# A change to a kernel

A Trainium2 kernel in Tile for eight cores. Each change is traced through the code before it is run; then its result is given, and at the end why.

## The inputs

From the reference program:

~~~python
D_MODEL = 2048
BATCH = 1
SEQ = 256
DEPTH = 2
RET_HEADS = 8
RET_QK_DIM = D_MODEL // 16
RET_V_DIM = 2 * RET_QK_DIM
RET_QK_WIDTH = RET_HEADS * RET_QK_DIM
RET_V_WIDTH = RET_HEADS * RET_V_DIM
RET_CHUNK = 128
RET_ROT_BASE = 10000.0
SWA_HEAD_DIM = 64
SWA_Q_HEADS = D_MODEL // SWA_HEAD_DIM
SWA_KV_HEADS = 8
SWA_Q_WIDTH = SWA_Q_HEADS * SWA_HEAD_DIM
SWA_KV_WIDTH = SWA_KV_HEADS * SWA_HEAD_DIM
SWA_WINDOW = 128
SWA_BLOCK = 128
IN_SPLITS = (RET_QK_WIDTH, RET_QK_WIDTH, RET_V_WIDTH, RET_V_WIDTH,
             SWA_Q_WIDTH, SWA_KV_WIDTH, SWA_KV_WIDTH, SWA_Q_WIDTH,
             D_MODEL, D_MODEL)
IN_WIDTH = sum(IN_SPLITS)
EPS = 1e-6
kernel_name = "hybrid_retention_swa_sink_adaln"
_drawn_inputs = setup_float32
def setup_float32(seed: int = 0) -> dict:
    key = jax.random.key(0)
    ks = jax.random.split(key, 14)
    d = D_MODEL
    f32 = jnp.float32
    nrm = lambda k, shape: jax.random.normal(k, shape, f32)
    return {
        "x": nrm(ks[0], (BATCH, SEQ, d)),
        "c": nrm(ks[1], (BATCH, d)),
        "norm_w": 1.0 + 0.02 * nrm(ks[2], (DEPTH, d)),
        "ada_w": nrm(ks[3], (DEPTH, d, 3 * d)) * (0.5 * d ** -0.5),
        "ada_b": 0.01 * nrm(ks[4], (DEPTH, 3 * d)),
        "w_in": nrm(ks[5], (DEPTH, d, IN_WIDTH)) * (d ** -0.5),
        "ret_gn_w": 1.0 + 0.02 * nrm(ks[6], (DEPTH, RET_V_WIDTH)),
        "attn_sinks": nrm(ks[7], (DEPTH, SWA_Q_HEADS)),
        "w_ret_o": nrm(ks[8], (DEPTH, RET_V_WIDTH, d)) * (RET_V_WIDTH ** -0.5),
        "w_swa_o": nrm(ks[9], (DEPTH, SWA_Q_WIDTH, d)) * (SWA_Q_WIDTH ** -0.5),
        "w_out": nrm(ks[10], (DEPTH, d, d)) * (d ** -0.5),
        "final_norm_w": 1.0 + 0.02 * nrm(ks[11], (d,)),
    }
def setup_float32(seed=0):
    import zlib
    import numpy as np
    out = dict(_drawn_inputs(seed))
    spreads = {}
    factors = {'norm_w': 8.0, 'ada_b': 7.167, 'ret_gn_w': 8.0, 'attn_sinks': 8.0, 'final_norm_w': 2.909}
    for name, (base, spread) in spreads.items():
        noise = np.random.default_rng([zlib.crc32(name.encode()), seed]).standard_normal(out[name].shape)
        drawn = base * np.exp(spread * noise) if base else spread * noise
        out[name] = __import__('jax').numpy.asarray(drawn.astype(out[name].dtype))
    for name, factor in factors.items():
        out[name] = (out[name] * factor).astype(out[name].dtype)
    return out
def setup_inputs():
    return {k: jnp.asarray(v).astype(jnp.bfloat16) for k, v in setup_float32(0).items()}
~~~

## The kernel

This version passes the check below. Parts that the changes do not touch are left out, as marked.

~~~python
import numpy as np
import ml_dtypes
import concourse.bass as bass
from concourse import mybir
BF = mybir.dt.bfloat16
HF = mybir.dt.float16
F32 = mybir.dt.float32
ALU = mybir.AluOpType
ACT = mybir.ActivationFunctionType
AX = mybir.AxisListType
D = 2048
EPS = 1e-6
# ... lines 13 to 15 left out
def _tables():
    half = 64
    inv = 1.0 / (10000.0 ** np.linspace(0.0, 1.0, half, dtype=np.float32).astype(np.float64))
    pos = np.arange(256, dtype=np.float64)
    ang = inv[:, None] * pos[None, :]
    cos = np.concatenate([np.cos(ang), np.cos(ang)], 0).astype(np.float32)
    sin = np.concatenate([np.sin(ang), -np.sin(ang)], 0).astype(np.float32)
    rot = np.concatenate([cos, sin], 1)
    h = np.arange(8, dtype=np.float64)
    log_g = np.log1p(-np.exp2(-5.0 - h))
    m = np.arange(128)[:, None]
    n = np.arange(128)[None, :]
    dec = np.zeros((8, 128, 2, 128))
    for i in range(8):
        dec[i, :, 0] = np.exp(log_g[i] * (n + 128 - m))
        dec[i, :, 1] = np.where(n >= m, np.exp(log_g[i] * np.maximum(n - m, 0)), 0.0)
    dec = (dec * 128 ** -0.5 / 64).astype(np.float32).reshape(8 * 128, 256)
    q = np.arange(128)[:, None]
# ... lines 34 to 40 stand in the diff
    PS = bass.MemoryType.PSUM
    groups = [list(range(8))]
    out = outs[0]
    if len(out.shape) == 3:
        out = out[0]
    x = ins["x"][0]
    rot_np, dec_np, mask_np, ident_np = _tables()
    rot_d = nc.inline_tensor(rot_np, name="rot_tab")
# ... lines 49 to 56 stand in the diff
        tc.tile_pool(name="xch", bufs=1) as xp_,
        tc.tile_pool(name="wk", bufs=2) as kp,
        tc.tile_pool(name="psP", bufs=3, space=PS) as psP,
        tc.tile_pool(name="psA", bufs=4, space=PS) as psA,
        tc.tile_pool(name="psM", bufs=1, space=PS) as psM,
    ):
        hist = []
        def load(dst, src):
            i = nc.sync.dma_start(out=dst, in_=src)
            if len(hist) >= WINDOW:
                tc.add_manual_dep(
                    i.ins, hist[-WINDOW].ins.name,
                    mybir.DependencyInfo(mybir.DependencyClass.Sync, mybir.DependencyReason.DATA),
                    reason="load window")
            hist.append(i)
        def load_cols(dst, mat, col0, width, kper=None):
            v = mat.rearrange("(k p) n -> p k n", p=128)
            if kper is None:
                kper = max(1, min(16, 1024 // width))
            for k0 in range(0, 16, kper):
                load(dst[:, k0:k0 + kper, :], v[:, k0:k0 + kper, bass.ds(sp * width + col0, width)])
# ... lines 78 to 83 stand in the diff
            v = vec2d.rearrange("a (r p) -> a r p", p=128)
            for i in range(a):
                nc.scalar.dma_start(out=rows[r0 + 2 * i:r0 + 2 * i + 2, :], in_=v[i, bass.ds(ap_ * 2, 2), :])
        NW, GN, AB, FN = 16, 20, 24, 36
        vec_rows(AB, ins["ada_b"].rearrange("l (t n) -> (l t) n", t=3), 12)
        vec_rows(NW, ins["norm_w"], 4)
        nc.scalar.dma_start(out=xo[:], in_=x.rearrange("(h p) d -> p h d", p=128)[:, :, bass.ds(ap_ * 256, 256)])
        vec_rows(GN, ins["ret_gn_w"], 4)
        vec_rows(FN, ins["final_norm_w"].rearrange("(a n) -> a n", a=1), 2)
        sink_b = cp.tile([128, 2, 4], BF, name="sink_b")
        for l in range(2):
            nc.scalar.dma_start(out=sink_b[:, l, :], in_=ins["attn_sinks"][l:l + 1, bass.ds(ap_ * 4, 4)].broadcast_to([128, 4]))
        ada = ins["ada_w"]
        ada_t = {}
        def load_ada(l, part):
            t = wp.tile([128, 16, 256], BF, name="ada", tag="ada%d" % (part % 2))
            load_cols(t, ada[l], part * D, 256)
            ada_t[l, part] = t
        WA, WG, WM, WO, WS, WX = {}, {}, {}, {}, {}, {}
        def load_A(l):
            w = ins["w_in"][l]
            t = wp.tile([128, 16, 896], BF, name="wA")
            load_cols(t[:, :, 0:128], w, 0, 128)
            load_cols(t[:, :, 128:256], w, 1024, 128)
            load_cols(t[:, :, 256:512], w, 6144, 256)
            load_cols(t[:, :, 512:576], w, 8192, 64)
            load_cols(t[:, :, 576:640], w, 8704, 64)
            load_cols(t[:, :, 640:896], w, 2048, 256)
            WA[l] = t
        def load_G(l):
            w = ins["w_in"][l]
            t = wp.tile([128, 16, 512], BF, name="wG")
            load_cols(t[:, :, 0:256], w, 4096, 256)
            load_cols(t[:, :, 256:512], w, 9216, 256)
            WG[l] = t
        def load_M(l):
            w = ins["w_in"][l]
            t = wp.tile([128, 16, 512], BF, name="wM")
            load_cols(t[:, :, 0:256], w, 11264, 256)
            load_cols(t[:, :, 256:512], w, 13312, 256)
            WM[l] = t
        def load_O(l):
            for dct, nm in ((WO, "w_ret_o"), (WS, "w_swa_o")):
                t = wp.tile([128, 16, 256], BF, name=nm)
                load_cols(t, ins[nm][l], 0, 256)
                dct[l] = t
        def load_X(l):
            t = wp.tile([128, 16, 256], BF, name="wX")
            load_cols(t, ins["w_out"][l], 0, 256)
            WX[l] = t
# ... lines 134 to 141 stand in the diff
        dec = cp.tile([128, 2, 128], F32, name="dec")
        nc.sync.dma_start(out=dec[:], in_=dec_d[bass.ds(sp * 128, 128), :].rearrange("p (a n) -> p a n", a=2))
# ... lines 144 to 167 stand in the diff
        nc.vector.memset(ones_b[:], 1.0)
        sink = cp.tile([128, 2, 4], F32, name="sink")
        nc.vector.tensor_copy(sink[:], sink_b[:])
        kz = []
        for l in range(2):
            t = cp.tile([128, 2, 256], HF, name="kz%d" % l)
            nc.vector.memset(t[:], 0.0)
            kz.append(t)
        crow = cp.tile([64, 128], F32, name="crow")
        nc.scalar.activation(crow[0:16, :], rows[0:16, :], ACT.Tanh, scale=0.5)
        nc.vector.scalar_tensor_tensor(crow[0:16, :], crow[0:16, :], 1.0, rows[0:16, :], ALU.add, ALU.mult)
        chl = cp.tile([64, 128], BF, name="chl")
        nc.vector.memset(chl[:], 0.0)
        nc.vector.tensor_scalar(crow[0:16, :], crow[0:16, :], 0.5, None, ALU.mult)
        nc.vector.tensor_copy(chl[0:16, :], crow[0:16, :])
        nc.vector.tensor_tensor(chl[32:48, :], crow[0:16, :], chl[0:16, :], ALU.subtract)
        ps_c = psM.tile([128, 64], BF, name="ps_c", tag="m")
        nc.tensor.transpose(ps_c[:], chl[:], ident[0:64, 0:64])
        cact = cp.tile([128, 16, 2], BF, name="cact")
        nc.vector.tensor_copy(cact[:].rearrange("p k t -> p t k"), ps_c[:].rearrange("p (t k) -> p t k", t=2)[:, :, 0:16])
        ps_v = psM.tile([128, 64], BF, name="ps_v", tag="m")
# ... lines 189 to 209 stand in the diff
                sem_i[0] += 1
                inc = cc.remote_dma_broadcast_einops(dst, src, remote_sem=s, repeat=pat)
                cc.wait_inc(s, inc, acquire=[dst])
            P3 = "R p c -> S p R c"
            P4 = "R p a c -> S p R a c"
            def matvec(l, part):
                ps = psM.tile([128, 2, 2], F32, name="ps_mod", tag="m")
                t = ada_t[l, part]
                for j in range(2):
                    for k in range(16):
                        nc.tensor.matmul(ps[:, j, :], lhsT=t[:, k, j * 128:(j + 1) * 128], rhs=cact[:, k, :],
                                         start=k == 0, stop=k == 15)
                r = kp.tile([128, 2], F32, name="modr")
                nc.vector.tensor_reduce(r[:], ps[:], AX.X, ALU.add)
                return r
            def bias(l, part):
# ... lines 226 to 242 stand in the diff
                t = cp.tile([128, 2], F32, name="gth%d" % l)
# ... lines 244 to 249 stand in the diff
                sq = kp.tile([128, 2, 128], HF, name="sq")
                nc.scalar.activation(sq[:], xT[l][:, :, hs], ACT.Square)
                ps = psM.tile([128, 1], F32, name="ps_ss", tag="m")
                for j in range(2):
                    nc.tensor.matmul(ps[:], lhsT=sq[:, j, :], rhs=ones_b[:], start=j == 0, stop=j == 1)
                pay = sX[l][h]
                nc.vector.tensor_copy(pay[:, 256:258].bitcast(F32), ps[:])
                if l < 2:
                    for j in range(2):
                        nc.scalar.activation(pay[:, j * 128:(j + 1) * 128], xT[l][:, j, hs], ACT.Copy, scale=scw[l][:, j:j + 1])
                else:
                    fx = kp.tile([128, 2, 128], HF, name="fx", tag="b256")
                    for j in range(2):
                        nc.vector.tensor_scalar(fx[:, j, :], xT[l][:, j, hs], vecs[:, FN + j:FN + j + 1], None, ALU.mult)
                    pt = psA.tile([128, 256], HF, name="pt_f", tag="a")
                    for j in range(2):
                        nc.tensor.transpose(pt[:, j * 128:(j + 1) * 128], fx[:, j, :], ident_h[:])
                    nc.scalar.copy(pay[:, 0:256], pt[:])
                gather(rX[l][h][:].bitcast(F32), pay[:].bitcast(F32), P3)
            ctx = {}
            def stats(l, h):
                r = rX[l][h]
                ms = kp.tile([128, 1], F32, name="ms")
                nc.vector.tensor_reduce(ms[:], r[:, :, 256:258].bitcast(F32).rearrange("p a b -> p (a b)"), AX.X, ALU.add)
                nc.vector.tensor_scalar(ms[:], ms[:], 1.0 / D, EPS, ALU.mult, ALU.add)
                rn = kp.tile([128, 1], F32, name="rn")
                nc.gpsimd.tensor_tensor(rn[:], ms[:], nhalf[:], ALU.pow)
                return ms, rn
            def recv_x(l, h):
                ms, rn = stats(l, h)
                hr = kp.tile([128, 1], F32, name="hr")
                nc.vector.tensor_scalar(hr[:], rn[:], 0.5, None, ALU.mult)
                sd = kp.tile([128, 1], F32, name="sd")
                nc.vector.tensor_tensor(sd[:], ms[:], rn[:], ALU.mult)
                dg = kp.tile([128, 2, 128], F32, name="dg")
                nc.vector.tensor_scalar(dg[:, 0, :], ident_f[:], sd[:], None, ALU.mult)
                nc.vector.tensor_scalar(dg[:, 1, :], ident_f[:], rn[:], None, ALU.mult)
                ps = psM.tile([128, 2, 128], F32, name="ps_bc", tag="m")
                nc.tensor.matmul(ps[:], lhsT=ones_f[:], rhs=dg[:], start=True, stop=True)
                bc = kp.tile([128, 2, 128], F32, name="bc")
                nc.scalar.copy(bc[:], ps[:])
                sbc, rbc = bc[:, 0, :], bc[:, 1, :]
                v = kp.tile([128, 16, 128], HF, name="v", tag="v")
                for k in range(16):
                    nc.vector.scalar_tensor_tensor(
                        v[:, k, :], sbc, rS[l][:, k // 2, (k % 2):(k % 2) + 1],
                        rX[l][h][:, k // 2, (k % 2) * 128:(k % 2) * 128 + 128], ALU.mult, ALU.add)
                rr = kp.tile([128, 2, 128], F32, name="rr")
# ... lines 298 to 356 stand in the diff
                n = h + 1
                ps = psA.tile([128, 2, 128], F32, name="ps_s", tag="a")
                for i in range(n):
# ... lines 360 to 365 stand in the diff
                bn = kp.tile([128, 6], F32, name="bn")
                nc.vector.bn_stats(bn[:], pr[:])
                mv = kp.tile([128, 2], F32, name="mv")
                nc.vector.bn_aggr(mv[:], bn[:])
                g = kp.tile([128, 1], F32, name="g")
                nc.vector.tensor_scalar(g[:], mv[:, 1:2], EPS / 4096, None, ALU.add)
                nc.gpsimd.tensor_tensor(g[:], g[:], nhalf[:], ALU.pow)
                nc.vector.tensor_tensor(g[:], g[:], c["hr"][:], ALU.mult)
                rg = kp.tile([128, 256], F32, name="rg", tag="f256")
# ... lines 375 to 380 stand in the diff
                for j in range(2):
                    o = GN + 2 * l + j
                    nc.scalar.activation(sR[l][h][:, j, :], pt[:, j, :], ACT.Copy, scale=vecs[:, o:o + 1])
                gather(rR[l][h][:], sR[l][h][:], P4)
            def att_swa(l, h):
                c = ctx[l, h]
                nk = 128 * (h + 1)
                k0 = 256 - nk
                mx = kp.tile([128, 4], F32, name="mx")
                pss = []
                for p in range(2):
# ... lines 392 to 398 stand in the diff
                nc.vector.tensor_tensor(mx[:], mx[:], sink[:, l, :], ALU.max)
                nc.vector.tensor_scalar(nm[:], mx[:], -1.0, None, ALU.mult)
                es = kp.tile([128, 4], F32, name="es")
                nc.vector.tensor_tensor(es[:], sink[:, l, :], nm[:], ALU.add)
                nc.scalar.activation(es[:], es[:], ACT.Exp)
                den = kp.tile([128, 4], F32, name="den")
                pb = kp.tile([128, 4, 256], HF, name="pb")
                for hd in range(4):
                    nc.scalar.activation(pb[:, hd, 0:nk], pss[hd // 2][:, hd % 2, 0:nk], ACT.Exp, bias=nm[:, hd:hd + 1],
                                         accum_out=den[:, hd:hd + 1])
# ... lines 409 to 422 stand in the diff
                        nc.tensor.matmul(po[:, hd, :], lhsT=pT[:, hd, b, :], rhs=ctx[l, b]["vv"][:, 0:64], start=b == 0, stop=b == nb - 1)
                ao = kp.tile([128, 4, 64], F32, name="ao", tag="f256")
# ... lines 425 to 435 stand in the diff
                for i, (w, r) in enumerate(((WO[l], rR[l][h]), (WS[l], rA[l][h]))):
                    for t in range(2):
# ... lines 438 to 443 stand in the diff
                gather(rM[l][h][:], sM[l][h][:], P4)
            def wout(l, h):
                hs = slice(h * 128, (h + 1) * 128)
                pw = psP.tile([128, 2, 128], F32, name="pw", tag="p")
                for t in range(2):
# ... lines 449 to 491 stand in the diff
                nc.vector.tensor_scalar(ot[:, 0:4], rX[2][h][:, 0:4, 0:256], rn[:], None, ALU.mult)
                nc.scalar.activation(ot[:, 4:8], rX[2][h][:, 4:8, 0:256], ACT.Copy, scale=rn[:])
                nc.sync.dma_start(out=out[h * 128:(h + 1) * 128, :], in_=ot[:].rearrange("p a b -> p (a b)"))
~~~

## The check

Each version is built for the chip and then run in the instruction-level simulator with its race detector on. The run must end, and the outputs must be finite and agree with the reference within bounds. A version can fail by a data race, a semaphore race, a deadlock, NaN or inf, wrong values, a read of memory that it has not written, or a refusal by the build. The simulator fills memory that was never written with NaN and refuses most reads of bytes that still belong to an earlier tile. Tile gives a tile its slot at its first write; tiles of one tag take their slots in the order in which the code first writes them, while other ready work may be reordered; a deadlock over slots is found when the kernel is built.

## Change 1, to the kernel above

~~~diff
--- before.py
+++ after.py
@@ -34,7 +34,7 @@
     k = np.arange(256)[None, :]
     dist = q + 128 - k
     mask = np.where((dist >= 0) & (dist < 128), 0.0, -1e30).astype(ml_dtypes.bfloat16)
-    ident = np.eye(128, dtype=np.float32)
+    ident = np.eye(128).astype(ml_dtypes.bfloat16)
     return rot, dec, mask, ident
 def kernel(tc, ins, outs):
     nc = tc.nc
@@ -49,8 +49,6 @@
     dec_d = nc.inline_tensor(dec_np, name="dec_tab")
     mask_d = nc.inline_tensor(mask_np, name="mask_tab")
     ident_d = nc.inline_tensor(ident_np, name="ident_tab")
-    sp = nc.sync.partition_id()
-    ap_ = nc.scalar.partition_id()
     with (
         tc.tile_pool(name="wt", bufs=1) as wp,
         tc.tile_pool(name="cst", bufs=1) as cp,
@@ -78,6 +76,15 @@
         rows = cp.tile([64, 128], BF, name="rows")
         nc.vector.memset(rows[:], 0.0)
         nc.scalar.dma_start(out=rows[0:16, :], in_=ins["c"].rearrange("a (k p) -> (a k) p", p=128))
+        ident = cp.tile([128, 128], BF, name="ident")
+        nc.sync.dma_start(out=ident[:], in_=ident_d[:, :])
+        xn = wp.tile([128, 2, 2048], BF, name="xn", tag="w_swa_o")
+        xv = x.rearrange("(h p) d -> p h d", p=128)
+        for h in range(2):
+            for q in range(2):
+                load(xn[:, h, q * 1024:(q + 1) * 1024], xv[:, h, q * 1024:(q + 1) * 1024])
+        sp = nc.sync.partition_id()
+        ap_ = nc.scalar.partition_id()
         xo = cp.tile([128, 2, 256], BF, name="xo")
         def vec_rows(r0, vec2d, n_rows):
             a = vec2d.shape[0]
@@ -134,8 +141,6 @@
         SH, SC, GT = 0, 1, 2
         load_ada(0, SC)
         load_ada(0, SH)
-        ident_f = cp.tile([128, 128], F32, name="ident_f")
-        nc.sync.dma_start(out=ident_f[:], in_=ident_d[:, :])
         rot = cp.tile([128, 512], F32, name="rot")
         nc.sync.dma_start(out=rot[:], in_=rot_d[:, :])
         load_A(0)
@@ -144,24 +149,30 @@
         mask = cp.tile([128, 256], BF, name="mask")
         nc.sync.dma_start(out=mask[:], in_=mask_d[:, :])
         load_G(0)
-        load_M(0)
-        load_O(0)
-        load_ada(0, GT)
-        load_X(0)
-        load_ada(1, SC)
-        load_ada(1, SH)
-        load_A(1)
-        load_G(1)
-        load_M(1)
-        load_O(1)
-        load_ada(1, GT)
-        load_X(1)
-        ident = cp.tile([128, 128], BF, name="ident")
-        nc.vector.tensor_copy(ident[:], ident_f[:])
+        t0 = wp.tile([128, 16, 256], F32, name="t0", tag="wM")
+        u0 = wp.tile([128, 16, 256], HF, name="u0", tag="ada1")
+        junk = wp.tile([128, 2048], BF, name="junk", tag="wX")
+        def late_loads():
+            load_M(0)
+            load_O(0)
+            load_ada(0, GT)
+            load_X(0)
+            load_ada(1, SC)
+            load_ada(1, SH)
+            load_A(1)
+            load_G(1)
+            load_M(1)
+            load_O(1)
+            load_ada(1, GT)
+            load_X(1)
+        ident_f = cp.tile([128, 128], F32, name="ident_f")
+        nc.vector.tensor_copy(ident_f[:], ident[:])
         ident_h = cp.tile([128, 128], HF, name="ident_h")
-        nc.vector.tensor_copy(ident_h[:], ident_f[:])
+        nc.vector.tensor_copy(ident_h[:], ident[:])
         ones_f = cp.tile([128, 128], F32, name="ones_f")
         nc.vector.memset(ones_f[:], 1.0)
+        half_f = cp.tile([128, 1], F32, name="half_f")
+        nc.vector.memset(half_f[:], 0.5)
         nhalf = cp.tile([128, 1], F32, name="nhalf")
         nc.vector.memset(nhalf[:], -0.5)
         ones_b = cp.tile([128, 1], HF, name="ones_b")
@@ -189,21 +200,21 @@
         nc.tensor.transpose(ps_v[:], rows[:], ident[0:64, 0:64])
         vecs = cp.tile([128, 64], F32, name="vecs")
         nc.vector.tensor_copy(vecs[:], ps_v[:])
-        rX = [[xp_.tile([128, 8, 258], HF, name="rX%d%d" % (l, h)) for h in range(2)] for l in range(2)]
+        rX = [[xp_.tile([128, 8, 258], HF, name="rX%d%d" % (l, h)) for h in range(2)] for l in range(1)]
         rR = [[xp_.tile([128, 8, 2, 128], HF, name="rR%d%d" % (l, h)) for h in range(2)] for l in range(1)]
         rA = [[xp_.tile([128, 8, 2, 128], HF, name="rA%d%d" % (l, h)) for h in range(2)] for l in range(1)]
         rM = [[xp_.tile([128, 8, 2, 128], HF, name="rM%d%d" % (l, h)) for h in range(2)] for l in range(1)]
-        rS = [xp_.tile([128, 8, 2], F32, name="rS%d" % l) for l in range(2)]
+        rS = [xp_.tile([128, 8, 4 - 2 * l], F32, name="rS%d" % l) for l in range(2)]
         sX = [[xp_.tile([128, 258], HF, name="sX%d%d" % (l, h)) for h in range(2)] for l in range(3)]
         sR = [[xp_.tile([128, 2, 128], HF, name="sR%d%d" % (l, h)) for h in range(2)] for l in range(1)] * 2
         sA = [[xp_.tile([128, 2, 128], HF, name="sA%d%d" % (l, h)) for h in range(2)] for l in range(1)] * 2
         sM = [[xp_.tile([128, 2, 128], HF, name="sM%d%d" % (l, h)) for h in range(2)] for l in range(1)] * 2
-        sS = [xp_.tile([128, 2], F32, name="sS%d" % l) for l in range(2)]
+        sS = [xp_.tile([128, 4 - 2 * l], F32, name="sS%d" % l) for l in range(2)]
         flat = lambda g: [t for r in g for t in (r if isinstance(r, list) else [r])]
         shared = [t[:] for t in flat(rX) + flat(rR) + flat(rA) + flat(rM) + rS]
-        rX.append(rX[0])
+        rX = rX * 3
         rR, rA, rM = rR * 2, rA * 2, rM * 2
-        with tc.collective(replica_groups=groups, shared_outs=shared, sems=6 + 12 + 2) as cc:
+        with tc.collective(replica_groups=groups, shared_outs=shared, sems=4 + 12 + 2) as cc:
             sem_i = [0]
             def gather(dst, src, pat):
                 s = cc.sems[sem_i[0]]
@@ -226,17 +237,17 @@
                 o = AB + (l * 3 + part) * 2
                 return vecs[:, o:o + 2]
             scw = {}
-            shall = {}
             gth = {}
             def mod_scale(l):
                 ps = matvec(l, SC)
                 t = cp.tile([128, 2], F32, name="scw%d" % l)
                 nc.vector.scalar_tensor_tensor(t[:], ps[:], 1.0, bias(l, SC), ALU.add, ALU.add)
-                nc.vector.tensor_tensor(t[:], t[:], vecs[:, NW + 2 * l:NW + 2 * l + 2], ALU.mult)
+                o = sS[l][:, 0:2] if l == 0 else t[:]
+                nc.vector.tensor_tensor(o, t[:], vecs[:, NW + 2 * l:NW + 2 * l + 2], ALU.mult)
                 scw[l] = t
             def mod_shift(l):
                 ps = matvec(l, SH)
-                nc.vector.tensor_tensor(sS[l][:], ps[:], bias(l, SH), ALU.add)
+                nc.vector.tensor_tensor(sS[l][:, 2 - 2 * l:4 - 2 * l], ps[:], bias(l, SH), ALU.add)
                 gather(rS[l][:], sS[l][:], P3)
             def mod_gate(l):
                 ps = matvec(l, GT)
@@ -244,6 +255,27 @@
                 nc.vector.tensor_tensor(t[:], ps[:], bias(l, GT), ALU.add)
                 nc.vector.tensor_scalar(t[:], t[:], 0.5, None, ALU.mult)
                 gth[l] = t
+            clock = [0.0]
+            bgs = []
+            def run(gen):
+                for dt in gen:
+                    clock[0] += dt
+                    for b in list(bgs):
+                        while b[1] <= clock[0]:
+                            try:
+                                b[1] = max(b[1], clock[0]) + next(b[0])
+                            except StopIteration:
+                                bgs.remove(b)
+                                break
+            def back(gen, delay=0.0):
+                bgs.append([gen, clock[0] + delay])
+            def flush():
+                while bgs:
+                    for b in list(bgs):
+                        try:
+                            next(b[0])
+                        except StopIteration:
+                            bgs.remove(b)
             xT = [cp.tile([128, 2, 256], F32, name="xT%d" % l) for l in range(3)]
             def send_x(l, h):
                 hs = slice(h * 128, (h + 1) * 128)
@@ -298,59 +330,97 @@
                 hs = slice(h * 128, (h + 1) * 128)
                 nc.vector.tensor_tensor(rr[:, 0, :], rot[:, hs], rbc, ALU.mult)
                 nc.vector.tensor_tensor(rr[:, 1, :], rot[:, 256 + h * 128:256 + (h + 1) * 128], rbc, ALU.mult)
-                ctx[l, h] = dict(v=v, rn=rn, hr=hr, rbc=rbc, rr=rr)
-            def proj_qv(l, h):
-                c = ctx[l, h]
-                v = c["v"]
+                ctx[l, h] = dict(v=lambda k, v=v: v[:, k, :], rn=rn, hr=hr, rbc=rbc, rr=(rr[:, 0, :], rr[:, 1, :]))
+            bc2 = lambda t: t.unsqueeze(1).broadcast_to([t.shape[0], 2, 128])
+            def proj_qv(l, order):
                 w = WA[l]
-                pq = psP.tile([128, 4, 128], F32, name="pq", tag="p")
-                for t in range(4):
+                for piece, h in order:
+                    c = ctx[l, h]
+                    v = c["v"]
+                    hs = slice(h * 128, (h + 1) * 128)
+                    rr, rbc = c["rr"], c["rbc"]
+                    if piece == 0:
+                        c["pq"] = psP.tile([128, 4, 128], F32, name="pq", tag="p")
+                    if piece == 4:
+                        c["pk"] = psP.tile([128, 512], F32, name="pk", tag="p")
+                    pq = c["pq"]
                     for k in range(16):
-                        nc.tensor.matmul(pq[:, t, :], lhsT=w[:, k, t * 128:(t + 1) * 128], rhs=v[:, k, :],
-                                         start=k == 0, stop=k == 15)
-                pk = psP.tile([128, 512], F32, name="pk", tag="p")
-                for k in range(16):
-                    nc.tensor.matmul(pk[:, 0:128], lhsT=w[:, k, 512:640], rhs=v[:, k, :], start=k == 0, stop=k == 15)
-                for k in range(16):
-                    nc.tensor.matmul(pk[:, 128:448], lhsT=v[:, k, :], rhs=w[:, k, 576:896], start=k == 0, stop=k == 15)
-                rr, rbc = c["rr"], c["rbc"]
-                a = kp.tile([128, 2, 128], F32, name="rot_a")
-                b = kp.tile([128, 2, 128], F32, name="rot_b")
-                bc2 = lambda t: t.unsqueeze(1).broadcast_to([t.shape[0], 2, 128])
-                nc.vector.tensor_tensor(a[:], pq[:, 0:2, :], bc2(rr[:, 0, :]), ALU.mult)
-                nc.vector.tensor_tensor(b[0:64], pq[64:128, 0:2, :], bc2(rr[64:128, 1, :]), ALU.mult)
-                nc.vector.tensor_tensor(b[64:128], pq[0:64, 0:2, :], bc2(rr[0:64, 1, :]), ALU.mult)
-                qk = cp.tile([128, 2, 128], HF, name="qk%d%d" % (l, h))
-                nc.vector.tensor_tensor(qk[:], a[:], b[:], ALU.add)
-                qs = kp.tile([128, 2, 128], HF, name="qs")
-                nc.vector.tensor_tensor(qs[:], pq[:, 2:4, :], bc2(rbc), ALU.mult)
-                hs = slice(h * 128, (h + 1) * 128)
-                nc.vector.scalar_tensor_tensor(kz[l][0:64, 0, hs], pk[0:64, 0:128], 0.125, rbc[0:64], ALU.mult, ALU.mult)
-                nc.vector.scalar_tensor_tensor(kz[l][64:128, 1, hs], pk[0:64, 0:128], 0.125, rbc[0:64], ALU.mult, ALU.mult)
-                vv = cp.tile([128, 320], HF, name="vv%d%d" % (l, h))
-                nc.scalar.activation(vv[:], pk[:, 128:448], ACT.Copy, scale=c["rn"][:])
-                c.update(qk=qk, qs=qs, vv=vv)
-            def proj_g(l, h):
-                c = ctx[l, h]
-                pg = psP.tile([128, 512], F32, name="pg", tag="p")
-                for k in range(16):
-                    nc.tensor.matmul(pg[:], lhsT=c["v"][:, k, :], rhs=WG[l][:, k, :], start=k == 0, stop=k == 15)
-                t = kp.tile([128, 512], F32, name="tg", tag="f512")
-                nc.scalar.activation(t[:], pg[:], ACT.Tanh, scale=c["hr"][:])
-                sg = kp.tile([128, 512], HF, name="sg")
-                nc.vector.scalar_tensor_tensor(sg[:], t[:], 1.0, pg[:], ALU.add, ALU.mult)
-                c["sg"] = sg
+                        if piece < 4:
+                            nc.tensor.matmul(pq[:, piece, :], lhsT=w[:, k, piece * 128:(piece + 1) * 128], rhs=v(k),
+                                             start=k == 0, stop=k == 15)
+                        elif piece == 4:
+                            nc.tensor.matmul(c["pk"][:, 0:128], lhsT=w[:, k, 512:640], rhs=v(k), start=k == 0, stop=k == 15)
+                        else:
+                            nc.tensor.matmul(c["pk"][:, 128:448], lhsT=v(k), rhs=w[:, k, 576:896], start=k == 0, stop=k == 15)
+                        if k % 4 == 3:
+                            yield 0.264 if piece < 5 else 0.66
+                    if piece == 1:
+                        a = kp.tile([128, 2, 128], F32, name="rot_a")
+                        b = kp.tile([128, 2, 128], F32, name="rot_b")
+                        nc.vector.tensor_tensor(a[:], pq[:, 0:2, :], bc2(rr[0]), ALU.mult)
+                        nc.vector.tensor_tensor(b[0:64], pq[64:128, 0:2, :], bc2(rr[1][64:128]), ALU.mult)
+                        nc.vector.tensor_tensor(b[64:128], pq[0:64, 0:2, :], bc2(rr[1][0:64]), ALU.mult)
+                        qk = cp.tile([128, 2, 128], HF, name="qk%d%d" % (l, h))
+                        nc.vector.tensor_tensor(qk[:], a[:], b[:], ALU.add)
+                        c["qk"] = qk
+                    elif piece == 3:
+                        if l == 0:
+                            hi = kp.tile([128, 2, 128], HF, name="qs")
+                            qs = kp.tile([128, 4, 128], HF, name="qhl", tag="sg")
+                            nc.scalar.copy(hi[:], pq[:, 2:4, :])
+                            for e in range(2):
+                                er = slice(e * 64, e * 64 + 64)
+                                nc.vector.tensor_copy(qs[0:64, e::2, :], hi[er])
+                                nc.vector.tensor_tensor(qs[64:128, e::2, :], pq[er, 2:4, :], hi[er], ALU.subtract)
+                        else:
+                            qs = kp.tile([128, 2, 128], HF, name="qs")
+                            nc.vector.tensor_tensor(qs[:], pq[:, 2:4, :], bc2(rbc), ALU.mult)
+                        c["qs"] = qs
+                    elif piece == 4:
+                        pk = c["pk"]
+                        if l == 0:
+                            nc.scalar.activation(kz[l][0:64, 0, hs], pk[0:64, 0:128], ACT.Copy, scale=0.125)
+                            nc.scalar.activation(kz[l][64:128, 0, hs], pk[0:64, 0:128], ACT.Copy, scale=0.125)
+                            nc.vector.scalar_tensor_tensor(kz[l][0:64, 1, hs], pk[0:64, 0:128], 0.125, kz[l][0:64, 0, hs], ALU.mult, ALU.subtract)
+                            nc.vector.tensor_copy(kz[l][64:128, 1, hs], kz[l][0:64, 1, hs])
+                        else:
+                            nc.vector.scalar_tensor_tensor(kz[l][0:64, 0, hs], pk[0:64, 0:128], 0.125, rbc[0:64], ALU.mult, ALU.mult)
+                            nc.vector.scalar_tensor_tensor(kz[l][64:128, 1, hs], pk[0:64, 0:128], 0.125, rbc[0:64], ALU.mult, ALU.mult)
+                    elif piece == 5:
+                        vv = cp.tile([128, 320], HF, name="vv%d%d" % (l, h))
+                        nc.scalar.activation(vv[:], c["pk"][:, 128:448], ACT.Copy, scale=c["rn"][:])
+                        c["vv"] = vv
+            def proj_g(l, order):
+                for g, h in order:
+                    c = ctx[l, h]
+                    if g == 0:
+                        c["pg"] = psP.tile([128, 512], F32, name="pg", tag="p")
+                        c["sg"] = kp.tile([128, 512], HF, name="sg")
+                    pg = c["pg"]
+                    cs = slice(g * 256, (g + 1) * 256)
+                    for k in range(16):
+                        nc.tensor.matmul(pg[:, cs], lhsT=c["v"](k), rhs=WG[l][:, k, cs], start=k == 0, stop=k == 15)
+                        if k % 4 == 3:
+                            yield 0.528
+                    t = kp.tile([128, 256], F32, name="tg", tag="f256")
+                    nc.scalar.activation(t[:], pg[:, cs], ACT.Tanh, scale=c["hr"][:])
+                    nc.vector.scalar_tensor_tensor(c["sg"][:, cs], t[:], 1.0, pg[:, cs], ALU.add, ALU.mult)
             def proj_m(l, h):
                 c = ctx[l, h]
                 pm = psP.tile([128, 4, 128], F32, name="pm", tag="p")
                 for t in range(4):
                     for k in range(16):
-                        nc.tensor.matmul(pm[:, t, :], lhsT=WM[l][:, k, t * 128:(t + 1) * 128], rhs=c["v"][:, k, :],
+                        nc.tensor.matmul(pm[:, t, :], lhsT=WM[l][:, k, t * 128:(t + 1) * 128], rhs=c["v"](k),
                                          start=k == 0, stop=k == 15)
-                z = kp.tile([128, 4, 128], F32, name="zm", tag="f512")
-                nc.vector.tensor_tensor(z[:], pm[:], c["rbc"].unsqueeze(1).broadcast_to([128, 4, 128]), ALU.mult)
+                        if k % 4 == 3:
+                            yield 0.264
                 tm = kp.tile([128, 4, 128], HF, name="tm")
-                nc.scalar.activation(tm[:], z[:], ACT.Tanh, scale=0.5)
+                if l == 0:
+                    nc.scalar.activation(tm[:], pm[:], ACT.Tanh, scale=0.5)
+                else:
+                    z = kp.tile([128, 4, 128], F32, name="zm", tag="f512")
+                    nc.vector.tensor_tensor(z[:], pm[:], c["rbc"].unsqueeze(1).broadcast_to([128, 4, 128]), ALU.mult)
+                    nc.scalar.activation(tm[:], z[:], ACT.Tanh, scale=0.5)
                 c["tm"] = tm
             def att_ret(l, h):
                 c = ctx[l, h]
@@ -360,6 +430,7 @@
                     nc.tensor.matmul(ps[:, 2 - n + i, :], lhsT=ctx[l, i]["qk"][:, 1, :], rhs=c["qk"][:, 0, :], start=True, stop=True)
                 st = kp.tile([128, 2, 128], HF, name="st")
                 nc.vector.tensor_tensor(st[:, 2 - n:, :], ps[:, 2 - n:, :], dec[:, 2 - n:, :], ALU.mult)
+                yield 0.9
                 pr = psA.tile([128, 256], F32, name="pr", tag="a")
                 for i in range(n):
                     nc.tensor.matmul(pr[:], lhsT=st[:, 2 - n + i, :], rhs=ctx[l, i]["vv"][:, 64:320], start=i == 0, stop=i == n - 1)
@@ -375,6 +446,7 @@
                 nc.vector.tensor_scalar(rg[:], pr[:], mv[:, 0:1], g[:], ALU.subtract, ALU.mult)
                 ro = kp.tile([128, 256], HF, name="ro", tag="b256")
                 nc.vector.tensor_tensor(ro[:], rg[:], c["sg"][:, 0:256], ALU.mult)
+                yield 3.0
                 pt = psA.tile([128, 2, 128], HF, name="pt_r", tag="a")
                 for j in range(2):
                     nc.tensor.transpose(pt[:, j, :], ro[:, j * 128:(j + 1) * 128], ident_h[:])
@@ -392,7 +464,13 @@
                     ps = psA.tile([128, 2, 256], F32, name="ps_w", tag="a")
                     nc.tensor.matmul(ps[:, :, 0:nk], lhsT=ident[:], rhs=mask[:, k0:].unsqueeze(1).broadcast_to([128, 2, nk]),
                                      start=True, stop=False)
-                    nc.tensor.matmul(ps[:, :, 0:nk], lhsT=c["qs"][:, p, :], rhs=kz[l][:, :, 0:nk], start=False, stop=True)
+                    if l == 0:
+                        for e in range(2):
+                            for i in range(2):
+                                nc.tensor.matmul(ps[:, e, 0:nk], lhsT=c["qs"][:, 2 * p + e, :], rhs=kz[l][:, i, 0:nk],
+                                                 start=False, stop=i == 1 and e == 1)
+                    else:
+                        nc.tensor.matmul(ps[:, :, 0:nk], lhsT=c["qs"][:, p, :], rhs=kz[l][:, :, 0:nk], start=False, stop=True)
                     nc.vector.tensor_reduce(mx[:, 2 * p:2 * p + 2], ps[:, :, 0:nk], AX.X, ALU.max)
                     pss.append(ps)
                 nm = kp.tile([128, 4], F32, name="nm")
@@ -409,14 +487,18 @@
                 nc.vector.tensor_tensor(den[:], den[:], es[:], ALU.add)
                 nc.vector.reciprocal(den[:], den[:])
                 nc.vector.tensor_scalar(den[:], den[:], c["hr"][:], None, ALU.mult)
+                yield 4.0
                 pt = psA.tile([128, 4, 2, 128], HF, name="pt_p", tag="a")
                 nb = h + 1
                 for hd in range(4):
                     for b in range(nb):
                         nc.tensor.transpose(pt[:, hd, b, :], pb[:, hd, b * 128:(b + 1) * 128], ident_h[:])
+                    if hd < 3:
+                        yield 0.4
                 pT = kp.tile([128, 4, 2, 128], HF, name="pT")
                 nc.vector.tensor_copy(pT[:, 0:2, 0:nb, :], pt[:, 0:2, 0:nb, :])
                 nc.scalar.copy(pT[:, 2:4, 0:nb, :], pt[:, 2:4, 0:nb, :])
+                yield 0.9
                 po = psA.tile([128, 4, 64], F32, name="po", tag="a")
                 for hd in range(4):
                     for b in range(nb):
@@ -425,11 +507,16 @@
                 nc.vector.tensor_tensor(ao[:], po[:], den[:].unsqueeze(2).broadcast_to([128, 4, 64]), ALU.mult)
                 ag = kp.tile([128, 256], HF, name="ag", tag="b256")
                 nc.vector.tensor_tensor(ag[:], ao[:].rearrange("p a b -> p (a b)"), c["sg"][:, 256:512], ALU.mult)
+                yield 1.2
                 pa = psA.tile([128, 2, 128], HF, name="pt_a", tag="a")
                 for j in range(2):
                     nc.tensor.transpose(pa[:, j, :], ag[:, j * 128:(j + 1) * 128], ident_h[:])
                 nc.scalar.copy(sA[l][h][:], pa[:])
                 gather(rA[l][h][:], sA[l][h][:], P4)
+            def att(l, h):
+                yield from att_ret(l, h)
+                yield 0.3
+                yield from att_swa(l, h)
             def oproj(l, h):
                 c = ctx[l, h]
                 po = psP.tile([128, 4, 128], F32, name="po2", tag="p")
@@ -438,6 +525,8 @@
                         for k in range(16):
                             nc.tensor.matmul(po[:, 2 * i + t, :], lhsT=w[:, k, t * 128:(t + 1) * 128], rhs=r[:, k // 2, k % 2, :],
                                              start=k == 0, stop=k == 15)
+                            if k % 4 == 3:
+                                yield 0.264
                 a = kp.tile([128, 4, 128], F32, name="mga", tag="f512")
                 nc.vector.scalar_tensor_tensor(a[:], c["tm"][:], 1.0, po[:], ALU.add, ALU.mult)
                 nc.vector.tensor_tensor(sM[l][h][:], a[:, 0:2, :], a[:, 2:4, :], ALU.add)
@@ -449,43 +538,79 @@
                     for k in range(16):
                         nc.tensor.matmul(pw[:, t, :], lhsT=WX[l][:, k, t * 128:(t + 1) * 128], rhs=rM[l][h][:, k // 2, k % 2, :],
                                          start=k == 0, stop=k == 15)
+                        if k % 4 == 3:
+                            yield 0.264
                 for t in range(2):
                     nc.vector.scalar_tensor_tensor(xT[l + 1][:, t, hs], pw[:, t, :], gth[l][:, t:t + 1], xT[l][:, t, hs], ALU.mult, ALU.add)
+            from contextlib import ExitStack
+            stack = ExitStack()
+            stack.enter_context(tc.manual_schedule(engines={mybir.EngineType.PE}))
+            ms = cp.tile([128, 2], F32, name="ms0")
+            for h in range(2):
+                nc.scalar.activation(junk[:], xn[:, h, :], ACT.Square, accum_out=ms[:, h:h + 1])
+            nc.vector.tensor_scalar(ms[:], ms[:], 1.0 / D, EPS, ALU.mult, ALU.add)
+            rn0 = cp.tile([128, 2], F32, name="rn0")
+            nc.gpsimd.tensor_tensor(rn0[:], ms[:], nhalf[:].broadcast_to([128, 2]), ALU.pow)
+            dg = kp.tile([128, 2, 128], F32, name="dg")
+            for h in range(2):
+                nc.vector.tensor_scalar(dg[:, h, :], ident_f[:], rn0[:, h:h + 1], None, ALU.mult)
+            pxs = [psA.tile([128, 4, 2, 128], BF, name="px", tag="a") for g in range(4)]
+            for h in range(2):
+                for k in range(16):
+                    nc.tensor.transpose(pxs[k // 4][:, k % 4, h, :], xn[:, h, k * 128:(k + 1) * 128], ident[:])
+            ps = psM.tile([128, 2, 128], F32, name="ps_bc", tag="m")
+            nc.tensor.matmul(ps[:], lhsT=ones_f[:], rhs=dg[:], start=True, stop=True)
+            bc = kp.tile([128, 2, 128], F32, name="bc")
+            nc.scalar.copy(bc[:], ps[:])
+            for g in range(4):
+                nc.vector.tensor_tensor(t0[:, 4 * g:4 * g + 4, :], pxs[g][:].rearrange("p k h n -> p k (h n)"),
+                                        bc[:].rearrange("p h n -> p (h n)").unsqueeze(1).broadcast_to([128, 4, 256]), ALU.mult)
+            mod_scale(0)
+            mod_shift(0)
+            for k in range(16):
+                r = rS[0][:, k // 2, :]
+                if k % 2:
+                    nc.vector.tensor_scalar(u0[:, k, :], t0[:, k, :], r[:, 1:2], r[:, 3:4], ALU.mult, ALU.add)
+                else:
+                    nc.scalar.activation(u0[:, k, :], t0[:, k, :], ACT.Identity, scale=r[:, 0:1], bias=r[:, 2:3])
+            late_loads()
             px = psA.tile([128, 2, 2, 128], BF, name="px", tag="a")
             for j in range(2):
                 for h in range(2):
                     nc.tensor.transpose(px[:, j, h, :], xo[:, h, j * 128:(j + 1) * 128], ident[:])
             nc.vector.tensor_copy(xT[0][:].rearrange("p j (h n) -> p j h n", h=2), px[:])
-            mod_scale(0)
-            send_x(0, 0)
-            send_x(0, 1)
-            mod_shift(0)
+            for h in range(2):
+                hs = slice(h * 128, (h + 1) * 128)
+                ctx[0, h] = dict(v=lambda k, hs=hs: u0[:, k, hs], rn=ones_f[:, 0:1], hr=half_f, rbc=ones_f[:],
+                                 rr=(rot[:, hs], rot[:, 256 + h * 128:256 + (h + 1) * 128]))
+            qv_order = ([(p, h) for p in range(6) for h in range(2)],
+                        [(0, 0), (1, 0), (2, 0), (3, 0), (0, 1), (1, 1), (2, 1), (3, 1), (4, 0), (5, 0), (4, 1), (5, 1)])
+            g_order = ([(0, 0), (0, 1), (1, 0), (1, 1)], [(0, 0), (1, 0), (0, 1), (1, 1)])
             for l in range(2):
-                recv_x(l, 0)
-                recv_x(l, 1)
-                proj_qv(l, 0)
-                proj_qv(l, 1)
-                proj_g(l, 0)
-                att_ret(l, 0)
-                att_swa(l, 0)
-                proj_g(l, 1)
-                att_ret(l, 1)
-                att_swa(l, 1)
-                proj_m(l, 0)
-                proj_m(l, 1)
-                if l == 0:
-                    mod_gate(0)
-                oproj(l, 0)
-                oproj(l, 1)
+                if l == 1:
+                    recv_x(l, 1)
+                run(proj_qv(l, qv_order[l]))
+                g = proj_g(l, g_order[l])
+                back(att(l, 0), 2.5)
+                run(g)
+                back(att(l, 1), 0)
+                run(proj_m(l, 0))
+                run(proj_m(l, 1))
+                mod_gate(l)
+                flush()
+                run(oproj(l, 0))
+                run(oproj(l, 1))
                 if l == 0:
                     mod_scale(1)
+                run(wout(l, 0))
+                send_x(l + 1, 0)
+                if l == 0:
                     mod_shift(1)
-                else:
-                    mod_gate(1)
-                wout(l, 0)
-                send_x(l + 1, 0)
-                wout(l, 1)
+                run(wout(l, 1))
                 send_x(l + 1, 1)
+                if l == 0:
+                    recv_x(1, 0)
+            stack.close()
             for h in range(2):
                 _, rn = stats(2, h)
                 ot = kp.tile([128, 8, 256], BF, name="ot", tag="v")
~~~

### Trace

1. The diff, in order.
   - `ident` becomes bf16 on the host and is loaded straight into a bf16 tile; `ident_f` and `ident_h` are now copies of it.
   - `sp` and `ap_` move below the `rows` load.
   - `xn` is added on tag "w_swa_o", `t0` on "wM", `u0` on "ada1", `junk` on "wX"; later weight loads move into `late_loads()`.
   - `half_f` is new. `rX` shrinks to one layer, used three times; `rS[0]` and `sS[0]` become 4 wide; sems become 4+12+2.
   - `mod_scale` and `mod_shift` write parts of `sS`. `run`, `back` and `flush` interleave generators.
   - `proj_qv`, `proj_g`, `proj_m`, `att_*`, `oproj` and `wout` become generators. Layer 0 stores q as hi/lo in `qhl`, tag "sg", and k as hi/lo in `kz`.
   - TensorE gets `manual_schedule`; layer 0 computes its input locally.

2. `ident` and the ids. `ident_tab` and `ident` are both bf16, so the sync DMA casts nothing. `load_cols` reads `sp` only when called, and its first call, `load_ada(0, SC)`, is after the assignment. `vec_rows` is also called after `ap_` is set. These names are bound in time.

3. Are the borrowed weight slots large enough and in order? Pool `wp` has one slot per tag.
   - `xn` is 2·2048·2 = 8 KiB, as is `w_swa_o`. `t0` is 16·256·4 = 16 KiB, as is `wM`. `u0` is 8 KiB, as is an ada tile. `junk` is 4 KiB against 8.
   - First writes on "ada1": `load_ada(0, SC)`, then `u0` after `mod_scale(0)` has read it, then `load_ada(1, SC)` inside `late_loads()`. The last waits for `proj_m(0, 1)`, whose `WM[0]` is loaded ahead of it in the same list.
   - "ada0" then takes GT(0) and SH(1); `load_ada(1, SH)` waits for `mod_gate(0)`, which needs only GT(0), loaded earlier.
   No load stands ahead of one that its own release needs.

4. Semaphores and exchange buffers. Gathers: two in `mod_shift`, four in `send_x` for l = 1, 2, and 2·2·3 = 12 for R, A, M. That is 18, equal to 4+12+2. Can a peer's layer-2 write into `rX` overtake a read for layer 1? The peer's `wout(1, h)` needs this core's `sM[1][h]`, which is computed from v(1, h), which is read from `rX`. The chain runs through waits, so the reuse is ordered.

5. Layer-0 modulation. `sS[0][:, 0:2]` gets the scale and `sS[0][:, 2:4]` the shift; for l = 1 the slice is `0:2` of a 2-wide tile. At k = 5, `r = rS[0][:, 2, :]` with columns 1 and 3; at k = 4, columns 0 and 2. Both match channel block 2r + j. All four columns are written before `gather(rS[l][:], sS[l][:], P3)`.

6. PSUM. The four `px` tiles are 4·2·128·2 = 2048 bytes, one bank each, and fill the four `psA` slots; they are evacuated through `bc`, whose matmul is in `psM`. In `psP` (3 slots) pq0, pq1, pk0 are live when pk1 is wanted; pq0's last readers belong to piece 3 of h = 0, already issued. In the attention generators only `pt_p` stays live across a yield, so two generators need at most 2 plus a pair of `ps_w`.

7. Hi/lo arithmetic. `qs[0:64, e::2]` holds hi and `qs[64:128, e::2]` holds lo; `kz` plane 0 holds k-hi in both halves, plane 1 k-lo in both. Summing over i gives (hi+lo)(khi+klo) for head 2p+e, on a bank that the mask matmul has started. The values are right, if the instructions get there.

8. Where does `qhl` live, and until when? The line is `qs = kp.tile([128, 4, 128], HF, name="qhl", tag="sg")`, and `kp` has `bufs=2`. `c["sg"] = kp.tile([128, 512], HF, name="sg")` gives no tag; a tile without one is tagged by its name, as `xn`'s tag "w_swa_o" for the tile named `nm` also assumes. So "sg" has two slots and in layer 0 four tenants, first written in this order: qhl(h0) and qhl(h1) at piece 3, then sg(h0) and sg(h1) in `proj_g`.

9. When does qhl(h0) leave its slot? Its only readers are the `ps_w` matmuls in `att_swa(0, 0)`: `lhsT=c["qs"][:, 2 * p + e, :]`. qhl(h1) is read only in `att_swa(0, 1)`. So the first write of sg(h0), the `scalar_tensor_tensor(c["sg"][:, cs], ...)` at g = 0, must wait for one of these.

10. Trace order on TensorE, with T the clock at `back(att(l, 0), 2.5)`; `proj_g` yields 0.528 each time.
    - Yield 5 (T+2.64): `ps_s` matmul, `st`; next at T+3.54.
    - Yield 7 (T+3.696): `pr` matmul, then on VectorE `ro = rg * c["sg"][:, 0:256]`; next at T+6.696.
    - Yield 13 (T+6.864): the `pt_r` transposes of `ro`; next at T+7.164.
    - Yield 14 (T+7.392): `att_swa(0, 0)` with mask and `qs` matmuls.
    So the `pt_r` transposes stand before the `ps_w` matmuls, as `att` also says: `yield from att_ret(l, h)` precedes `yield from att_swa(l, h)`.

11. Can TensorE take the `ps_w` matmuls first? They read nothing from the gate tile sg. But `stack.enter_context(tc.manual_schedule(engines={mybir.EngineType.PE}))` is open until `stack.close()` after both layers, and it names exactly that engine, so its order is the written one.

12. The loop then closes: sg(h0) needs a slot; the slot needs `ps_w` of `att_swa(0, 0)`; on TensorE that stands behind the `pt_r` transposes; those read `ro`; `ro` reads sg(h0). The other slot gives no way out: qhl(h1) is read in `att_swa(0, 1)`, started only by `back(att(l, 1), 0)` after `run(g)`, thus later still on TensorE. The old code kept `qs` on its own tag, with only the two sg tiles per layer on "sg".

13. Remaining places, briefly. `att(0, 0)` reads sg columns 256:512 only after 4.0 more units, past piece (1, 0). `half_f`, `nhalf` and `ones_f` are set by memset first. `late_loads()` follows the last uses of `t0`, `xn` and `junk`. None of these fails earlier.

14. Weighing. One fault was found, and it holds on every schedule that keeps TensorE's written order: two slots of tag "sg" filled by q tiles that outlive the wait for the gate tile. Slot assignment is made at build time, so the forecast is that the build stops with a deadlock over tag "sg" in layer 0. The doubt left is how strictly `manual_schedule` binds and how the untagged `sg` tile is named.

Verdict before the run: it deadlocks (chance of passing: 8 in 100).

### Result

The version deadlocked.

~~~text
concourse.bass_interp.DeadlockException: Deadlock detected!
Tile sg_734 (needed by I-753, InstTensorScalarPtr from kernel.py::407) is waiting for a slot of tag 'sg' (without tag= or offset=, a tile's tag is its name) of pool 'wk' (bufs=2); all of that tag's slots are held by qhl_626, qhl_649.
Tile ada_428 (needed by I-429, InstDMACopy from kernel.py::63) is waiting for a slot of tag 'ada1' of pool 'wt' (bufs=1); all of that tag's slots are held by u0_186.
Tile tg_790 (needed by I-791, InstActivation from kernel.py::406) is waiting for a slot of tag 'f256' of pool 'wk' (bufs=2); all of that tag's slots are held by rg_782, tg_751.
If the tiles on a line above must be live at the same time, raise bufs= for their tag or give some of them another tag.
Core 0, ins I-430, InstDMACopy from kernel.py::63 deadlocked waiting for instruction I-429, InstDMACopy from kernel.py::63 to start in instruction I-430
Core 0, ins I-431, InstDMACopy from kernel.py::63 deadlocked waiting for instruction I-430, InstDMACopy from kernel.py::63 to start in instruction I-431
Core 0, ins I-437, InstDMACopy from kernel.py::63 deadlocked waiting for instruction I-432, InstDMACopy from kernels/tile_own_adab4ba91fc
~~~

## Trying a fix

Steps 8 to 12 found it: `sg_734` is the gate tile of h = 0, held off by `qhl_626` and `qhl_649`. `ada_428` and `tg_790` wait downstream. The q tiles need other slots; tag "v" has two larger ones, unused until `recv_x(1, 0)`.

~~~diff
--- before.py
+++ after.py
@@ -367,5 +367,5 @@
                         if l == 0:
                             hi = kp.tile([128, 2, 128], HF, name="qs")
-                            qs = kp.tile([128, 4, 128], HF, name="qhl", tag="sg")
+                            qs = kp.tile([128, 4, 128], HF, name="qhl", tag="v")
                             nc.scalar.copy(hi[:], pq[:, 2:4, :])
                             for e in range(2):
~~~

Tag "sg" is left with two gate tiles per layer. Tag "v" gets two 1 KiB tenants in its two 4 KiB slots, so SBUF does not grow. Their last reads come by `flush()`, before the first v tile of layer 1. Other `wk` tiles kept across yields number at most two per tag, and `psA` needs at most three. The risk is a hidden race or wrong value in the new layer-0 path, which never ran. Chance of passing: 73 in 100.

The patched version passed the check.

The run confirms that, with both `qhl` tiles on tag "v", the build finishes and the simulator's check passes; the patched version was not run on a chip. It cures the fault and keeps the hi/lo product. The forecast's "`psA` needs at most three" holds for the attention generators only: the four `pxs` tiles fill all four slots earlier. Nothing visible is given up, since `v` of layer 1 follows `flush()`. A tag of its own for `qhl` would also break the loop, for 2 KiB more per partition; whether that fits is not shown.

## Why change 1 failed

The deciding rule is Tile's, as the message states it: without `tag=` or `offset=` a tile's tag is its name, so the gate tile `name="sg"` and `qhl` with `tag="sg"` draw on the same slots. A slot opens only after its tenant's last reader, and TensorE's written order puts that reader behind work that needs the next tenant.

Before the change `qs` had its own tag, and "sg" held only the two gate tiles of a layer.

On a chip. The build stops while the instructions are being ordered, so no program exists and nothing reaches a chip.

The trace in hindsight. The deciding steps 8, 10 and 12 hold: step 8 found four layer-0 tenants for two slots, step 10 the order and step 12 the loop. Recounted, yields of 0.528 give T+2.64, T+3.696, T+6.864 and T+7.392, as step 10 has them.

The result settles the doubt about the untagged name. The doubt about how strictly `manual_schedule` binds is not settled, since the message does not name the TensorE pair. The patched version passed, so this fault hid no second one that the check reports.

To carry over. When a change puts a new tile on an existing pool tag, list all tiles of that tag, untagged ones by name, in first-write order, and check that each slot's last reader does not wait for work that needs the next tenant, whether through data, through another slot or through its place on an engine with a fixed order.
